# A change to a kernel

A Trainium2 kernel in Tile for eight cores. Each change is traced through the code before it is run; then its result is given, and at the end why.

## The inputs

From the reference program:

~~~python
D_MODEL = 1024
BATCH = 1
SEQ = 512
DEPTH = 1
CHUNK = 64
N_LEFT_CHUNKS = 8
BAND = (N_LEFT_CHUNKS + 1) * CHUNK
HEAD_DIM = 64
N_HEADS_A = 8
N_HEADS_B = 8
WIDTH_A = N_HEADS_A * HEAD_DIM
WIDTH_B = N_HEADS_B * HEAD_DIM
POOL_WINDOWS = (2, 4, 8, 16)
N_POOL_GROUPS = len(POOL_WINDOWS)
POOL_GROUP_DIM = D_MODEL // 8
WIDTH_C = N_POOL_GROUPS * POOL_GROUP_DIM
N_BRANCHES = 3
MAX_REL_DIST = 2 * CHUNK
REL_TABLE = MAX_REL_DIST + CHUNK
D_FF = 2816
CONV_WIDTH = 3
Q_BLOCK = 128
EPS = 1e-6
IN_SIZES = (WIDTH_A, WIDTH_A, WIDTH_A, WIDTH_B, WIDTH_B, WIDTH_B, WIDTH_C,
            N_BRANCHES * D_MODEL)
IN_COLS = sum(IN_SIZES)
IN_SPLITS = [int(v) for v in np.cumsum(IN_SIZES)[:-1]]
kernel_name = "hybrid_chunk_causal_gated_branches"
_drawn_inputs = setup_float32
def setup_float32(seed: int = 0) -> dict:
    key = jax.random.key(0)
    ks = jax.random.split(key, 20)
    f32 = jnp.float32
    n = lambda k, shape, s: jax.random.normal(k, shape, f32) * s
    L = DEPTH
    return {
        "x": n(ks[0], (BATCH, SEQ, D_MODEL), 1.0),
        "norm_mix": 1.0 + n(ks[1], (L, D_MODEL), 0.05),
        "w_in": n(ks[2], (L, D_MODEL, IN_COLS), D_MODEL ** -0.5),
        "b_gate": n(ks[3], (L, N_BRANCHES * D_MODEL), 0.1),
        "q_norm_a": 1.0 + n(ks[4], (L, HEAD_DIM), 0.05),
        "k_norm_a": 1.0 + n(ks[5], (L, HEAD_DIM), 0.05),
        "rel_bias_a": n(ks[6], (L, N_HEADS_A, REL_TABLE), 0.5),
        "w_pool": n(ks[7], (L, N_POOL_GROUPS, POOL_GROUP_DIM, POOL_GROUP_DIM), POOL_GROUP_DIM ** -0.5),
        "pool_scale": 1.0 + n(ks[8], (L, WIDTH_C), 0.1),
        "w_branch_a": n(ks[9], (L, WIDTH_A, D_MODEL), WIDTH_A ** -0.5),
        "w_branch_b": n(ks[10], (L, WIDTH_B, D_MODEL), WIDTH_B ** -0.5),
        "w_branch_c": n(ks[11], (L, WIDTH_C, D_MODEL), WIDTH_C ** -0.5),
        "w_out": n(ks[12], (L, D_MODEL, D_MODEL), D_MODEL ** -0.5),
        "norm_ffn": 1.0 + n(ks[13], (L, D_MODEL), 0.05),
        "w_up": n(ks[14], (L, D_MODEL, 2 * D_FF), D_MODEL ** -0.5),
        "conv_w": n(ks[15], (L, CONV_WIDTH, 2 * D_FF), CONV_WIDTH ** -0.5),
        "conv_b": n(ks[16], (L, 2 * D_FF), 0.02),
        "w_down": n(ks[17], (L, D_FF, D_MODEL), D_FF ** -0.5),
    }
def setup_float32(seed=0):
    import zlib
    import numpy as np
    out = dict(_drawn_inputs(seed))
    spreads = {}
    factors = {'q_norm_a': 8.0, 'k_norm_a': 8.0, 'conv_b': 4.229}
    for name, (base, spread) in spreads.items():
        noise = np.random.default_rng([zlib.crc32(name.encode()), seed]).standard_normal(out[name].shape)
        drawn = base * np.exp(spread * noise) if base else spread * noise
        out[name] = __import__('jax').numpy.asarray(drawn.astype(out[name].dtype))
    for name, factor in factors.items():
        out[name] = (out[name] * factor).astype(out[name].dtype)
    return out
def setup_inputs():
    return {k: jnp.asarray(v).astype(jnp.bfloat16) for k, v in setup_float32(0).items()}
~~~

## The kernel

This version passes the check below.

~~~python
import contextlib
import ml_dtypes
import numpy as np
import concourse.bass as bass
from concourse import mybir
from concourse.replica_groups import get_cc_xor_peer_info
AF = mybir.ActivationFunctionType
ALU = mybir.AluOpType
AX = mybir.AxisListType
BF = mybir.dt.bfloat16
FH = mybir.dt.float16
F32 = mybir.dt.float32
ALL = ("core_a", "core_b", "hbm")
G = [list(range(8))]
S = 512
D = 1024
EPS = 1e-6
FT = ((0, 128), (128, 128), (256, 96))
def input_shard_spec():
    return {
        "rel_bias_a": (None, ALL, None),
        "b_gate": (None, ALL),
        "pool_scale": (None, ALL),
        "w_down": (None, None, ALL),
    }
def _consts():
    n = np.arange(128)
    eye = (n[:, None] == n[None, :]).astype(np.float32)
    anti = (n[:, None] == 127 - n[None, :]).astype(np.float32)
    tri = np.where(n[:, None] >= n[None, :], -8.0, 0.0)
    strict = np.where(n[:, None] >= n[None, :], -1e30, 0.0)
    chunk = np.where((n[:, None] < 64) & (n[None, :] >= 64), -1e30, 0.0)
    return eye.astype(ml_dtypes.bfloat16), np.concatenate([anti, tri, strict, chunk], 1).astype(ml_dtypes.bfloat16)
def _bands():
    out = np.zeros((8, 128, 384), np.float32)
    t = np.arange(128)
    for c in range(8):
        win = (2, 4, 8, 16)[c // 2]
        for blk, first in ((0, True), (1, False)):
            cnt = np.minimum(t + 1, win) if first else np.full(128, win)
            inside = (t[:, None] <= t[None, :]) & (t[:, None] > t[None, :] - win)
            out[c, :, blk * 128:(blk + 1) * 128] = inside / cnt[None, :] - np.eye(128)
        out[c, :, 256:384] = ((t[:, None] - 128) > t[None, :] - win) / win
    return out.astype(np.float16)
def kernel(tc, ins, outs):
    nc = tc.nc
    out = outs[0]
    pid = nc.partition_id()
    eye, csts = _consts()
    eye_d = nc.inline_tensor(eye, "kc_eye")
    cst_d = nc.inline_tensor(csts, "kc_consts")
    band_d = nc.inline_tensor(_bands(), "kc_bands")
    ET = mybir.EngineType
    def mm(o, l, r, start=True, stop=True):
        return nc.tensor.matmul(o, l, r, start=start, stop=stop)
    with tc.sbuf_pool(name="sb", bufs=1) as sb, tc.psum_pool(name="ps", bufs=4) as psp, \
            tc.tile_pool(name="dr", bufs=1, space=bass.MemoryType.DRAM) as dr, \
            tc.sbuf_pool(name="wk", bufs=2) as wk, \
            tc.manual_schedule(engines={ET.PE, ET.Activation, ET.DVE, ET.SP, ET.Pool}):
        def pg(shape, dt=F32):
            return psp.tile(shape, dt, name="bank_g", tag="g")
        def pz(shape, dt=F32):
            return psp.tile(shape, dt, name="bank_z", tag="z")
        x = ins["x"]
        w_in = ins["w_in"][0].rearrange("(t p) c -> p t c", p=128)
        nc.scalar.preload_act_table_set("natural_log_exp_and_others")
        xt = sb.tile([128, 4, D], BF, name="xt", tag="big0")
        rows1 = sb.tile([8, 128], BF, name="rows1")
        idb = sb.tile([128, 128], BF, name="idb")
        cst = sb.tile([128, 512], BF, name="cst")
        band = sb.tile([128, 384], FH, name="band")
        wqkv = sb.tile([128, 8, 3, 2, 64], BF, name="wqkv")
        wu = sb.tile([128, 8, 128], BF, name="wu")
        wg = sb.tile([128, 8, 384], BF, name="wg")
        erow = sb.tile([1, 192], BF, name="erow")
        erel = sb.tile([1, 512], FH, name="erel")
        rows = sb.tile([128, 128], BF, name="rows")
        ext = dr.tile([1, 512], FH, name="ext")
        hk = sb.tile([128, 256], FH, name="hk")
        wp = sb.tile([128, 128], BF, name="wp")
        crow = sb.tile([128, 352], BF, name="crow")
        xo = sb.tile([128, D], BF, name="xo")
        def ldw(xx):
            for br in range(2):
                nc.sync.dma_start(out=wqkv[:, :, xx, br, :],
                                  in_=w_in[:, :, bass.ds(pid * 64 + (br * 1536 + xx * 512), 64)])
        nc.gpsimd.dma_start(out=rows1[:], in_=ins["norm_mix"][0].rearrange("(t p) -> t p", p=128))
        nc.gpsimd.dma_start(out=erow[:], in_=ins["rel_bias_a"][0])
        nc.gpsimd.memset(rows[:], 0.0)
        nc.gpsimd.dma_start(out=rows[0:1, 0:64], in_=ins["q_norm_a"][:, :])
        nc.gpsimd.dma_start(out=rows[1:2, 0:64], in_=ins["k_norm_a"][:, :])
        nc.gpsimd.dma_start(out=rows[2:3, 0:64], in_=ins["pool_scale"][:, :])
        nc.gpsimd.dma_start(out=rows[3:6, :], in_=ins["b_gate"][0].rearrange("(t p) -> t p", p=128))
        nc.gpsimd.dma_start(out=rows[6:14, :], in_=ins["norm_ffn"][0].rearrange("(t p) -> t p", p=128))
        nc.gpsimd.memset(erel[:], 0.0)
        nc.gpsimd.tensor_tensor(erel[0:1, 64:256], erow[:], erow[0:1, 191:192].broadcast_to([1, 192]), ALU.subtract)
        nc.gpsimd.dma_start(out=ext[:], in_=erel[:])
        fin = [sb.tile([128, 8, 128], BF, name=f"fin{b}") for b in range(4)]
        def ldx(i):
            nc.sync.dma_start(out=xt[:, i, :], in_=x[0, 128 * i:128 * (i + 1), :])
        ldx(0)
        nc.sync.dma_start(out=idb[:], in_=eye_d[:, :])
        for i in range(1, 4):
            ldx(i)
        ldw(0)
        ldw(1)
        nc.sync.dma_start(out=cst[:], in_=cst_d[:, :])
        ldw(2)
        nc.sync.dma_start(out=wu[:], in_=w_in[:, :, bass.ds((pid // 2) * 128 + 3072, 128)])
        e0 = ext[0:1, 0:256]
        nc.sync.dma_start(out=hk[:], in_=bass.AP(tensor=e0.tensor, offset=e0.offset, ap=[[1, 128], [1, 256]]))
        for h in range(2):
            nc.sync.dma_start(out=wg[:, 4 * h:4 * h + 4], in_=w_in[:, 4 * h:4 * h + 4, bass.ds(pid * 384 + 3584, 384)])
        nc.sync.dma_start(out=band[:], in_=band_d[bass.ds(pid, 1), :, :].rearrange("o p c -> p (o c)"))
        nc.sync.dma_start(out=wp[:, 0:64], in_=ins["w_pool"][0, bass.ds(pid // 2, 1), :, bass.ds((pid % 2) * 64, 64)]
                          .rearrange("o c e -> c (o e)"))
        fill = sb.tile([128, 640], BF, name="fill")
        nc.vector.memset(fill[:, 0:128], -8.0)
        nc.vector.memset(fill[:, 384:640], 1.0)
        eps = sb.tile([128, 1], F32, name="eps")
        nc.vector.memset(eps[:], EPS)
        nc.vector.memset(fill[:, 128:256], 0.0)
        nc.vector.memset(fill[0:64, 128:192], 1.0 / 64)
        nc.vector.memset(fill[64:128, 192:256], 1.0 / 64)
        nc.vector.memset(fill[:, 256:384], 1.0 / 1024)
        I = idb[:]
        J = cst[:, 0:128]
        TRI = cst[:, 128:256]
        STRICT = cst[:, 256:384]
        CHUNK = cst[:, 384:512]
        NEG8 = fill[:, 0:128]
        ON64 = fill[:, 128:256]
        ON1K = fill[:, 256:384]
        ONE = fill[:, 384:640]
        def warm(n, cols=512):
            for _ in range(n):
                wps = pg([128, 512])
                mm(wps[:, 0:cols], fill[:, 0:128], fill[:, 0:cols])
        warm(3)
        hT = sb.tile([128, 8, S], FH, name="hT", tag="big1")
        qps = pg([128, S])
        kps = pg([128, S])
        ss = sb.tile([128, 4], F32, name="ss")
        rs = sb.tile([128, 4], F32, name="rs")
        rhl = sb.tile([128, 4], FH, name="rhl")
        rbs = sb.tile([128, S], F32, name="rbs")
        vec1 = sb.tile([128, 8], F32, name="vec1")
        tps = {}
        def stage_a(i):
            junk = wk.tile([128, D], BF, name="junk", bufs=1)
            nc.scalar.activation(junk[:], xt[:, i, :], AF.Square, scale=1.0 / 32, accum_out=ss[:, i:i + 1])
        def stage_t(i):
            tps[i] = [pz([128, 4, 128], BF) for _ in range(2)] if i == 0 else [pz([128, 8, 128], BF)]
            for k in range(8):
                t = tps[i][k // 4] if i == 0 else tps[i][0]
                nc.tensor.transpose(t[:, k % 4 if i == 0 else k, :], xt[:, i, 128 * k:128 * k + 128], I)
        def stage_e(i):
            n = 8 // len(tps[i])
            for j, t in enumerate(tps[i]):
                nc.vector.tensor_tensor(hT[:, n * j:n * j + n, 128 * i:128 * i + 128], t[:],
                                        vec1[:, n * j:n * j + n].unsqueeze(2).broadcast_to([128, n, 128]), ALU.mult)
        def stage_q(i, xx, dst):
            sl = slice(128 * i, 128 * i + 128)
            for k in range(8):
                mm(dst[:, sl], wqkv[:, k, xx], hT[:, k, sl], k == 0, k == 7)
        vp1 = pg([128, 8])
        mm(vp1[:], rows1[:], idb[0:8, 0:8])
        nc.vector.tensor_copy(vec1[:], vp1[:])
        for i in range(4):
            stage_a(i)
            stage_t(i)
            stage_e(i)
        nc.scalar.activation(rs[:], ss[:], AF.Ln, bias=eps[:])
        nc.scalar.activation(rs[:], rs[:], AF.Exp, scale=-0.5)
        qa = sb.tile([128, S], FH, name="qa")
        ka = sb.tile([128, S], FH, name="ka")
        nc.gpsimd.memset(wp[:, 64:128], 0.0)
        nc.gpsimd.memset(qa[64:128, :], 0.0)
        nc.gpsimd.memset(ka[64:128, :], 0.0)
        nc.gpsimd.tensor_copy(rhl[:], rs[:])
        nc.gpsimd.memset(crow[:], 0.0)
        nc.gpsimd.memset(xo[64:128, :], 0.0)
        for b in range(4):
            nc.gpsimd.memset(fin[b][:], 0.0)
        for i in range(3):
            stage_q(i, 0, qps)
        for i in range(2):
            stage_q(i, 1, kps)
        stage_q(3, 0, qps)
        rb = pg([128, S])
        for i in range(4):
            mm(rb[:, 128 * i:128 * i + 128], rhl[:, i:i + 1].broadcast_to([128, 128]), I)
        nc.scalar.copy(rbs[:], rb[:])
        for i in (2, 3):
            stage_q(i, 1, kps)
        qsc = sb.tile([128, S], FH, name="qsc")
        ksc = sb.tile([64, S], FH, name="ksc")
        kz = sb.tile([128, S], FH, name="kz")
        nc.gpsimd.memset(kz[0:64, :], 0.0)
        nc.vector.tensor_tensor(qsc[:], qps[:], rbs[:], ALU.mult)
        nc.vector.tensor_tensor(kz[64:128], kps[64:128], rbs[64:128], ALU.mult)
        nc.vector.tensor_tensor(ksc[:], kps[0:64], rbs[0:64], ALU.mult)
        vp = pz([128, 16])
        mm(vp[:], rows[:], I[:, 0:16])
        vec = sb.tile([128, 16], F32, name="vec")
        nc.vector.tensor_copy(vec[:], vp[:])
        gffn = vec[:, 6:14]
        nbg = sb.tile([128, 3], F32, name="nbg")
        nc.gpsimd.tensor_scalar_mul(nbg[:], vec[:, 3:6], 0.5)
        psc = sb.tile([64, 1], F32, name="psc")
        nc.gpsimd.tensor_scalar_mul(psc[:], vec[0:64, 2:3], 0.5)
        gq = sb.tile([64, 1], F32, name="gq")
        nc.gpsimd.tensor_scalar_mul(gq[:], vec[0:64, 0:1], 0.125)
        gk = vec[0:64, 1:2]
        wb = []
        for n, nm in enumerate(("w_branch_c", "w_branch_b", "w_branch_a")):
            t = sb.tile([128, 4, D], BF, name=f"wb{n}")
            src = ins[nm][0].rearrange("(p j) d -> p j d", j=4)
            for h in range(2):
                nc.sync.dma_start(out=t[:, 2 * h:2 * h + 2], in_=src[:, 2 * h:2 * h + 2])
            wb.append(t)
        nc.sync.dma_start(out=xo[0:64], in_=x[0, bass.ds(pid * 64, 64), :])
        nc.sync.dma_start(out=crow[0:6, :],
                          in_=ins["conv_w"][0].rearrange("j (h c) -> h j c", h=2)[:, :, bass.ds(pid * 352, 352)])
        nc.sync.dma_start(out=crow[6:8, :],
                          in_=ins["conv_b"][0].rearrange("(h c) -> h c", h=2)[:, bass.ds(pid * 352, 352)])
        wo = sb.tile([128, 8, D], BF, name="wo")
        for h in range(4):
            nc.sync.dma_start(out=wo[:, 2 * h:2 * h + 2, :],
                              in_=ins["w_out"][0, 256 * h:256 * h + 256, :].rearrange("(t p) d -> p t d", p=128))
        w_up = ins["w_up"][0].rearrange("(t p) c -> p t c", p=128)
        sq = sb.tile([128, S], BF, name="sq")
        rr = sb.tile([128, S], F32, name="rr")
        zs, zc, sp, ws = {}, {}, {}, {}
        def W(j):
            return S - 128 * j
        def z_mm(j):
            mm(zs[j][:, 0:W(j)], kz[:, 128 * j:128 * j + 128], qsc[:, 128 * j:S], True, False)
        def z_mask(j, last):
            mm(zs[j][:, 0:128], I, STRICT, False, last)
        def b_z(js):
            for j in js:
                zs[j] = pz([128, S])
                z_mm(j)
            for j in js:
                z_mask(j, True)
        def b_min(j):
            zc[j] = wk.tile([128, S], F32, name="zc", tag="f32w", bufs=5)
            nc.vector.tensor_scalar_min(zc[j][:, 0:W(j)], zs[j][:, 0:W(j)], 320.0)
        def b_e(j):
            nc.scalar.activation(zc[j][:, 0:W(j)], zc[j][:, 0:W(j)], AF.Exp, scale=0.125)
        def b_l(j):
            nc.scalar.activation(zc[j][:, 0:W(j)], zc[j][:, 0:W(j)], AF.Ln, bias=1.0)
        def b_sp(j):
            sp[j] = sb.tile([128, S], BF, name=f"sp{j}")
            nc.vector.scalar_tensor_tensor(sp[j][:, 0:W(j)], zs[j][:, 0:W(j)], 0.125, zc[j][:, 0:W(j)],
                                           ALU.mult, ALU.max)
        def b_c(j):
            z_mask(j, False)
            mm(zs[j][:, 0:W(j)], TRI, sp[j][:, 0:W(j)], False, j == 3)
            for jj in range(j + 1, 4):
                mm(zs[j][:, 128 * (jj - j):W(j)], NEG8, sp[jj][:, 0:W(jj)], False, jj == 3)
        def b_w(j):
            ws[j] = sb.tile([128, S], BF, name=f"w{j}")
            nc.scalar.activation(ws[j][:, 0:W(j)], zs[j][:, 0:W(j)], AF.Exp, scale=0.125)
        st, pm, pts = {}, {}, {}
        def a_s(i):
            n = 128 * (i + 1)
            st[i] = pg([128, S])
            s_ = st[i]
            mm(s_[:, 0:n], qa[:, 128 * i:128 * i + 128], ka[:, 0:n], True, False)
            mm(s_[:, 128 * i:n], hk[:, 0:128], J, False, False)
            if i > 0:
                mm(s_[:, 128 * (i - 1):128 * i], hk[:, 128:256], J, False, False)
            mm(s_[:, 128 * i + 64:n], I, CHUNK[:, 64:128], False, True)
        nms, sms = {}, {}
        def a_max(i):
            nms[i] = wk.tile([128, 1], F32, name="nm", bufs=4)
            nc.vector.tensor_reduce(nms[i][:], st[i][:, 0:128 * (i + 1)], AX.X, ALU.max, negate=True)
        def a_exp(i):
            n = 128 * (i + 1)
            pm[i] = wk.tile([128, S], BF, name="p", bufs=4)
            sms[i] = wk.tile([128, 1], F32, name="sm", bufs=4)
            nc.scalar.activation(pm[i][:, 0:n], st[i][:, 0:n], AF.Exp, bias=nms[i][:], accum_out=sms[i][:])
        def a_nrm(i):
            n = 128 * (i + 1)
            nc.vector.reciprocal(sms[i][:], sms[i][:])
            nc.vector.tensor_scalar_mul(pm[i][:, 0:n], pm[i][:, 0:n], sms[i][:])
        def a_t(i, pool, copy):
            pt = pool([128, 4, 128], BF)
            for j in range(i + 1):
                nc.tensor.transpose(pt[:, j, :], pm[i][:, 128 * j:128 * j + 128], I)
            pts[i] = wk.tile([128, 4, 128], BF, name="pts", bufs=4)
            copy(pts[i][:, 0:i + 1], pt[:, 0:i + 1])
        def a_pv(i):
            for j in range(i + 1):
                mm(oap[:, 128 * i:128 * i + 128], vv[:, j, :], pts[i][:, j, :], j == 0, j == i)
        gt = sb.tile([128, 3, S], BF, name="gt")
        gps = {}
        def g_mm(b, k0, k1):
            if k0 == 0:
                gps[b] = pg([128, S])
            for k in range(k0, k1):
                mm(gps[b][:], wg[:, k, 128 * b:128 * b + 128], hT[:, k, :], k == 0, k == 7)
        gsc = sb.tile([128, 3, S], FH, name="gsc")
        def g_r(b):
            nc.vector.tensor_tensor(gsc[:, b, :], gps[b][:], rbs[:], ALU.mult)
        def g_t(b):
            nc.scalar.activation(gt[:, b, :], gsc[:, b, :], AF.Tanh, scale=0.5, bias=nbg[:, b:b + 1])
        def xchg(dst, src, stream, **kw):
            with tc.collective(replica_groups=G, shared_outs=[dst], sems=1, stream=stream) as cc:
                (recv,) = cc.sems
                inc = cc.remote_dma_broadcast_einops(dst, src, remote_sem=recv, **kw)
                cc.wait_inc(recv, inc, acquire=[dst])
        vv = sb.tile([128, 4, 128], BF, name="vv")
        uu = sb.tile([128, 4, 128], BF, name="uu")
        def v_mm(ps, i, w):
            sl = slice(128 * i, 128 * i + 128)
            for k in range(8):
                mm(ps[:, i, :], hT[:, k, sl], w(k), k == 0, k == 7)
        def v_w(k):
            return wqkv[:, k, 2]
        def u_w(k):
            return wu[:, k, :]
        oc = sb.tile([64, S], BF, name="oc")
        oa = sb.tile([64, S], BF, name="oa")
        ob = sb.tile([128, S], BF, name="ob")
        pl = sb.tile([128, S], BF, name="pl")
        gr = sb.tile([128, 8, 3, 64], BF, name="gr")
        okt = [sb.tile([128, 4, 64], BF, name=f"okt{n}") for n in range(3)]
        class Sends:
            def __init__(self, dsts, stream):
                self.stack = contextlib.ExitStack()
                self.cc = self.stack.enter_context(
                    tc.collective(replica_groups=G, shared_outs=dsts, sems=len(dsts) + 1, stream=stream))
                self.srcs = []
            def send(self, dst, src, **kw):
                cc = self.cc
                sem = cc.sems[len(self.srcs)]
                inc = cc.remote_dma_broadcast_einops(dst, src, remote_sem=sem, local_sem=cc.sems[-1], **kw)
                cc.wait_inc(sem, inc, acquire=[dst])
                self.srcs.append(src)
            def close(self):
                n = len(self.srcs) * nc.gpsimd.remote_dma_broadcast_local_sem_inc
                self.cc.wait_inc(self.cc.sems[-1], n, acquire_for_writing=self.srcs, block_collective=True)
                self.stack.close()
        x2b = sb.tile([128, 8, 64], BF, name="x2b")
        h2c = sb.tile([128, 4, S + 2], FH, name="h2c")
        nc.gpsimd.memset(h2c[:, :, 0:2], 0.0)
        us = [sb.tile([128, S + 2], FH, name=f"us{n}") for n in range(2)]
        for n in range(2):
            nc.gpsimd.memset(us[n][:, 0:2], 0.0)
        h2f = [sb.tile([128, 4, S + 2], FH, name=f"h2p{h}") for h in range(2)]
        for h in range(2):
            nc.gpsimd.memset(h2f[h][:, :, 0:2], 0.0)
        h2p = [t[:, :, 2:S + 2] for t in h2f]
        r2a = sb.tile([128, 8, 64], FH, name="r2a")
        x2r = sb.tile([128, 8, 64], BF, name="x2r")
        mid = Sends([o[:] for o in okt] + [gr[:, :, 0:2], gr[:, :, 2],
                                           h2p[0][:, 0:1], h2p[0][:, 1:2], h2p[0][:, 2:4], h2p[1][:, 0:2], h2p[1][:, 2:4], r2a[:], x2r[:]], "m")
        def o_send(n, o):
            mid.send(okt[n][:], o.rearrange("p (c s) -> p c s", c=8), rearrange="R (p j) S s -> S (R p) j s",
                     sizes={"p": 16})
        vps = pg([128, 4, 128])
        nc.scalar.activation(sq[0:64, :], qsc[0:64, :], AF.Square)
        nc.scalar.activation(sq[64:128, :], ksc[0:64, :], AF.Square)
        v_mm(vps, 0, v_w)
        v_mm(vps, 1, v_w)
        b_z((3, 2, 1, 0))
        sps = pg([128, S])
        mm(sps[:], ON64, sq[:])
        v_mm(vps, 2, v_w)
        v_mm(vps, 3, v_w)
        ups = pg([128, 4, 128])
        for i in range(4):
            v_mm(ups, i, u_w)
        b_min(3)
        b_min(2)
        b_min(1)
        b_min(0)
        nc.scalar.activation(rr[:], sps[:], AF.Ln, bias=eps[:])
        nc.scalar.activation(rr[:], rr[:], AF.Exp, scale=-0.5)
        b_e(3)
        b_e(2)
        b_l(3)
        b_l(2)
        nc.vector.scalar_tensor_tensor(qa[0:64, :], qsc[0:64, :], gq[:], rr[0:64, :], ALU.mult, ALU.mult)
        nc.vector.scalar_tensor_tensor(ka[0:64, :], ksc[0:64, :], gk, rr[64:128, :], ALU.mult, ALU.mult)
        b_e(1)
        b_e(0)
        b_l(1)
        b_l(0)
        for i in range(4):
            nc.vector.tensor_scalar_mul(vv[:, i, :], vps[:, i, :], rs[:, i:i + 1])
        b_sp(3)
        b_sp(2)
        a_s(3)
        a_s(2)
        a_max(3)
        a_max(2)
        g_mm(0, 0, 4)
        z_mm(3)
        z_mm(2)
        b_c(3)
        b_c(2)
        a_exp(3)
        a_exp(2)
        b_sp(1)
        b_sp(0)
        for i in range(4):
            nc.scalar.activation(uu[:, i, :], ups[:, i, :], AF.Copy, scale=rs[:, i:i + 1])
        a_s(1)
        a_s(0)
        g_mm(0, 4, 8)
        z_mm(1)
        z_mm(0)
        b_c(1)
        b_c(0)
        a_max(1)
        a_max(0)
        b_w(3)
        b_w(2)
        a_exp(1)
        a_exp(0)
        b_w(1)
        b_w(0)
        g_r(0)
        a_nrm(3)
        a_nrm(2)
        a_nrm(1)
        a_nrm(0)
        nc.scalar.preload_act_table_set("silu_and_others")
        g_t(0)
        g_mm(1, 0, 8)
        g_r(1)
        g_t(1)
        ops_ = pz([128, S])
        for j in range(4):
            mm(ops_[:, 128 * j:S], vv[:, j, :], ws[j][:, 0:W(j)], j == 0, j == 3)
        nc.vector.tensor_scalar_mul(ob[64:128], ops_[64:128], 0.5)
        o_send(1, ob[64:128])
        mid.send(gr[:, :, 0:2], gt[:, 0:2].rearrange("p b (c s) -> p b c s", c=8), rearrange="R p b S s -> S p R b s")
        pp = pg([128, S])
        for i in range(4):
            sl = slice(128 * i, 128 * i + 128)
            mm(pp[:, sl], uu[:, i, :], band[:, 0:128] if i == 0 else band[:, 128:256], True, i == 0)
            if i:
                mm(pp[:, sl], uu[:, i - 1, :], band[:, 256:384], False, True)
        nc.scalar.copy(pl[:], pp[:])
        cv = sb.tile([128, 3, 8], F32, name="cv")
        FS = (slice(0, 256, 2), slice(1, 256, 2), slice(256, 352))
        for i, (o, n) in enumerate(FT):
            cp = pz([128, 8])
            mm(cp[0:n, :], crow[:, FS[i]], I[:, 0:8])
            nc.scalar.copy(cv[0:n, i, :], cp[0:n, :])
        wug = sb.tile([128, 8, 352], BF, name="wug")
        wuv = sb.tile([128, 8, 352], BF, name="wuv")
        def ldu(w_, c0, h):
            hs_ = slice(4 * h, 4 * h + 4)
            nc.gpsimd.memset(w_[0:1, hs_, 0:1], 0.0)
            nc.sync.dma_start(out=w_[:, hs_], in_=w_up[:, hs_, bass.ds(pid * 352 + c0, 352)])
        g_mm(2, 0, 4)
        mp = pg([128, S])
        mm(mp[:], wp[:], pl[:])
        nc.vector.tensor_scalar_mul(oc[:], mp[0:64], psc[:])
        o_send(0, oc[:])
        ldu(wug, 0, 0)
        a_t(0, pg, nc.scalar.copy)
        a_t(1, pg, nc.scalar.copy)
        a_t(2, pz, nc.vector.tensor_copy)
        a_t(3, pz, nc.vector.tensor_copy)
        g_mm(2, 4, 8)
        g_r(2)
        g_t(2)
        mid.send(gr[:, :, 2], gt[:, 2].rearrange("p (c s) -> p c s", c=8), rearrange="R p S s -> S p R s")
        oap = psp.tile([128, S], F32, name="oap", tag="z")
        for i in range(4):
            a_pv(i)
        nc.vector.tensor_scalar_mul(oa[:], oap[0:64], 0.5)
        o_send(2, oa[:])
        ldu(wug, 0, 1)
        ldu(wuv, 2816, 0)
        ldu(wuv, 2816, 1)
        gv = gr[:].rearrange("p r b s -> p (r b) s")
        ys = {}
        def y_mm(n, t0, t1):
            y = pg([128, t1 - t0, 64])
            for t in range(t0, t1):
                for j in range(4):
                    mm(y[:, t - t0, :], wb[n][:, j, 128 * t:128 * t + 128], okt[n][:, j, :], j == 0, j == 3)
            return y
        x2q = []
        def xo_mm(q):
            x2q.append(pz([128, 2, 64]))
            for t in range(2):
                c0 = 256 * q + 128 * t
                mm(x2q[q][:, t, :], xo[:, c0:c0 + 128], I[:, 0:64], t == 0, False)
        for q in range(3):
            xo_mm(q)
        parts = {}
        for n, b in ((1, 1), (0, 2)):
            y = [y_mm(n, 0, 8)] if n == 1 else [y_mm(n, 0, 4), y_mm(n, 4, 8)]
            m_ = sb.tile([128, 8, 64], BF, name=f"m{n}")
            parts[n] = m_
            ys[n] = y
            if n == 1:
                xo_mm(3)
        mt = sb.tile([128, 8, 64], BF, name="mt")
        m_ = sb.tile([128, 8, 64], BF, name="m2")
        lo, hi = slice(0, 4), slice(4, 8)
        ya = {h: y_mm(2, h.start, h.stop) for h in (lo, hi)}
        def gate_mul(dst, n, b, h, y):
            nc.vector.scalar_tensor_tensor(dst[:, h], gv[:, 8 * b + h.start:8 * b + h.stop, :], 1.0, y, ALU.add, ALU.mult)
        P, Q = parts[1], parts[0]
        gate_mul(P, 1, 1, lo, ys[1][0][:, lo])
        gate_mul(Q, 0, 2, lo, ys[0][0][:])
        gate_mul(P, 1, 1, hi, ys[1][0][:, hi])
        nc.vector.tensor_tensor(P[:, lo], P[:, lo], Q[:, lo], ALU.add)
        gate_mul(m_, 2, 0, lo, ya[lo][:])
        nc.vector.tensor_tensor(mt[:, lo], P[:, lo], m_[:, lo], ALU.add)
        gate_mul(Q, 0, 2, hi, ys[0][1][:])
        gate_mul(m_, 2, 0, hi, ya[hi][:])
        nc.vector.tensor_tensor(P[:, hi], P[:, hi], Q[:, hi], ALU.add)
        nc.vector.tensor_tensor(mt[:, hi], P[:, hi], m_[:, hi], ALU.add)
        for k0 in (0, 4):
            for q in range(4):
                for t in range(2):
                    c0 = 256 * q + 128 * t
                    for k in range(k0, k0 + 4):
                        mm(x2q[q][:, t, :], wo[:, k, c0:c0 + 128], mt[:, k, :], False, k == 7 and t == 1)
        sq2 = sb.tile([128, 8, 64], BF, name="sq2")
        nc.scalar.preload_act_table_set("natural_log_exp_and_others")
        for q in range(4):
            x2g = sb.tile([128, 2, 64], FH, name=f"x2g{q}")
            gf = gffn[:, 2 * q:2 * q + 2].unsqueeze(2).broadcast_to([128, 2, 64])
            nc.vector.tensor_tensor(x2g[:], x2q[q][:], gf, ALU.mult)
            for a, b in ((0, 1), (1, 2)) if q == 0 else ((0, 2),):
                c0 = 2 * (q % 2)
                mid.send(h2p[q // 2][:, c0 + a:c0 + b].rearrange("p t (c s) -> p t c s", c=8), x2g[:, a:b],
                        repeat="R p t s -> S p t R s")
            nc.scalar.activation(sq2[:, 2 * q:2 * q + 2], x2q[q][:], AF.Square)
        s2 = pg([128, 64])
        for t in range(8):
            mm(s2[:], ON1K, sq2[:, t, :], t == 0, t == 7)
        r2 = sb.tile([128, 64], F32, name="r2")
        r2b = sb.tile([128, 64], FH, name="r2b")
        nc.scalar.activation(r2[:], s2[:], AF.Ln, bias=eps[:])
        nc.scalar.activation(r2b[:], r2[:], AF.Exp, scale=-0.5)
        mid.send(r2a[:], r2b[:], repeat="R p s -> S p R s")
        for q in range(4):
            nc.scalar.copy(x2b[:, 2 * q:2 * q + 2], x2q[q][:])
        nc.scalar.preload_act_table_set("silu_and_others")
        mid.send(x2r[:], x2b[:], rearrange="R p S s -> S p R s")
        wdx = sb.tile([128, 8, 3, 2, 64], BF, name="wdx", tag="wqkv")
        wdx = wdx[:].rearrange("p t x b c -> p (t x b c)")
        wd = wdx[:, 0:2048].rearrange("p (r i c) -> p r i c", r=8, i=2)
        wd2 = wdx[:, 2048:2816].rearrange("p (j c) -> p j c", j=6)
        wdv = ins["w_down"][0].rearrange("(r f) c -> r f c", f=352)
        wdt = (wd[:, :, 0, :], wd[:, :, 1, :], wd2)
        nc.gpsimd.memset(wdx[:, 0:2816:128], 0.0)
        nc.sync.dma_start(out=wdx[:, 0:2048].rearrange("p (r c) -> p r c", r=8),
                          in_=wdv[:, 0:256, :].rearrange("r (p i) c -> p r (i c)", i=2))
        for r in range(8):
            nc.sync.dma_start(out=wdx[16 * r:16 * r + 16, 2048:2816],
                              in_=wdv[r, 256:352, :].rearrange("(p j) c -> p (j c)", j=6))
        mid.close()
        r2v = r2a[:].rearrange("p r s -> p (r s)")
        ag0 = sb.tile([128, 2, 8, 256], BF, name="ag0", tag="big0")
        ag1 = sb.tile([128, 2, 8, 256], BF, name="ag1", tag="big1")
        ag2 = sb.tile([128, 2, 6, 256], BF, name="ag2", tag="wb0")
        agh = {(i, h): t[:, h] for i, t in enumerate((ag0, ag1, ag2)) for h in range(2)}
        ac = Sends(list(agh.values()) + [f[:] for f in fin], "a")
        fo = [sb.tile([128, 128], BF, name=f"fo{b}") for b in range(4)]
        def up0():
            up = [pg([128, S]) for _ in range(2)]
            for k in range(8):
                for wt, u in zip((wug, wuv), up):
                    mm(u[:], wt[:, k, FS[0]], h2p[k // 4][:, k % 4, :], k == 0, k == 7)
            return up
        h2z = [h2f[0], h2c]
        def scale(h, h0):
            eng = nc.gpsimd if h and h0 else nc.vector
            eng.tensor_tensor(h2z[h][:, :, h0 + 2:h0 + 258], h2p[h][:, :, h0:h0 + 256],
                              r2v[:, h0:h0 + 256].unsqueeze(1).broadcast_to([128, 4, 256]), ALU.mult)
        def evac0(h0):
            for u, p in zip(us, up):
                nc.vector.tensor_tensor(u[:, h0 + 2:h0 + 258], p[:, h0:h0 + 256], r2v[:, h0:h0 + 256], ALU.mult)
        def upx(i, s0, pool):
            n = FT[i][1]
            pair = []
            for wt in (wug, wuv):
                u = pool([128, S])
                for k in range(8):
                    mm(u[0:n, 0:258], wt[:, k, FS[i]], h2z[k // 4][:, k % 4, s0:s0 + 258], k == 0, k == 7)
                pair.append(u)
            return pair
        def work(name, dt=FH, bufs=2):
            return wk.tile([128, 256], dt, name=name, bufs=bufs)
        class Glu:
            def __init__(self, i, pair, dst):
                self.i, self.pair, self.dst, self.n = i, pair, dst, FT[i][1]
                self.c, self.cf = {}, {}
            def w(self, half, j):
                return cv[0:self.n, self.i, 3 * half + j:3 * half + j + 1]
            def b(self, half):
                return cv[0:self.n, self.i, 6 + half:7 + half]
            def a(self, half, j):
                return self.pair[half][:, j:j + 256]
            def base(self, half):
                self.c[half] = work(f"c{half}")
                nc.scalar.activation(self.c[half][0:self.n], self.a(half, 2), AF.Identity, scale=self.w(half, 2),
                                     bias=self.b(half))
            def gate_act(self):
                self.base(0)
                self.t1 = work("ta0")
                nc.scalar.activation(self.t1[0:self.n], self.a(0, 1), AF.Copy, scale=self.w(0, 1))
            def gate_dve(self, eng):
                n = self.n
                t0, cf = work("tb0"), work("cf0")
                nc.vector.scalar_tensor_tensor(t0[0:n], self.a(0, 0), self.w(0, 0), self.t1[0:n], ALU.mult, ALU.add)
                eng.tensor_tensor(cf[0:n], t0[0:n], self.c[0][0:n], ALU.add)
                self.cf[0] = cf
            def silu(self):
                self.sg = work("sg")
                nc.scalar.activation(self.sg[0:self.n], self.cf[0][0:self.n], AF.Silu)
            def pool_base(self):
                self.c[1] = work("c1")
                nc.gpsimd.tensor_scalar(self.c[1][0:self.n], self.a(1, 2), self.w(1, 2), self.b(1), ALU.mult, ALU.add)
            def val(self):
                n = self.n
                t0, cf = work("tb1"), work("cf1")
                nc.vector.scalar_tensor_tensor(t0[0:n], self.a(1, 1), self.w(1, 1), self.c[1][0:n], ALU.mult, ALU.add)
                nc.vector.scalar_tensor_tensor(cf[0:n], self.a(1, 0), self.w(1, 0), t0[0:n], ALU.mult, ALU.add)
                self.cf[1] = cf
            def out(self):
                n = self.n
                act = work("act", BF, 6)
                nc.vector.tensor_tensor(act[0:n], self.sg[0:n], self.cf[1][0:n], ALU.mult)
                if self.i == 2:
                    ac.send(self.dst, act[0:n], repeat="R (p j) s -> S (R p) j s", sizes={"p": 16})
                else:
                    ac.send(self.dst, act[0:n], repeat="R p s -> S p R s")
        def down(i, b, last=None):
            for r in range(6 if i == 2 else 8):
                a_ = agh[i, b // 2][:, r, 128 * (b % 2):128 * (b % 2) + 128]
                mm(dps[b][:], a_, wdt[i][:, r, :], False, last is not None and r == 5)
            if last:
                last(fo[b][:], dps[b][:])
        up = up0()
        scale(0, 0)
        scale(0, 256)
        scale(1, 0)
        evac0(0)
        gl = [Glu(0, [u[:, 256 * h:256 * h + 258] for u in us], agh[0, h]) for h in range(2)]
        gl[0].pool_base()
        scale(1, 256)
        evac0(256)
        for g in gl:
            g.gate_act()
        gl[1].pool_base()
        gl[0].gate_dve(nc.vector)
        gl[0].silu()
        gl[0].val()
        gl[1].gate_dve(nc.vector)
        gl[0].out()
        gl[1].val()
        dps = []
        def dp(b, pool):
            dps.append(pool([128, 128]))
            mm(dps[b][:], x2r[:].rearrange("p r s -> p (r s)")[:, 128 * b:128 * b + 128], I, True, False)
            down(0, b)
        for i, h, pool in ((1, 0, pg), (2, 0, pz), (1, 1, pz), (2, 1, pg)):
            n = FT[i][1]
            pair = upx(i, 256 * h, pool)
            if (i, h) == (1, 1):
                dp(0, pg)
                dp(1, pg)
            g = Glu(i, [u[0:n, 0:258] for u in pair], agh[i, h])
            prev = gl[-1]
            g.gate_act()
            prev.silu()
            g.base(1)
            g.gate_dve(nc.vector if (i, h) == (2, 1) else nc.gpsimd)
            prev.out()
            g.val()
            gl.append(g)
        gl[-1].silu()
        cc = ac.cc
        fsem = cc.sems[6:10]
        def p2p(blocks):
            for arm in tc.SwitchCoreId([ET.Pool]):
                chip = arm.logical - arm.logical % 8
                rank = arm.logical % 8
                peer = get_cc_xor_peer_info(arm.logical, rank, node_id_4=arm.node_id_4)
                for b in blocks:
                    cc.remote_dma(fin[b][:, rank, :], fo[b][:], remote_sem=fsem[b], pid=peer.peer_pid,
                                  routing_id=peer.peer_routing_id, dma_engine_mask=peer.peer_dma_mask)
                if rank == 0:
                    total = 0
                    for r in range(8):
                        m = get_cc_xor_peer_info(chip + r, r, node_id_4=arm.node_id_4).peer_dma_mask
                        total += bin(m).count("1")
                    for b in blocks:
                        cc.wait_inc(fsem[b], total, acquire=[fin[b][:]])
        for b in (0, 1):
            down(1, b)
        for b in (0, 1):
            down(2, b, nc.scalar.copy)
        p2p((0, 1))
        gl[-1].out()
        dp(2, pz)
        dp(3, pz)
        for b in (2, 3):
            down(1, b)
        for b in (2, 3):
            down(2, b, nc.vector.tensor_copy)
        p2p((2, 3))
        ac.close()
        for b in range(4):
            nc.sync.dma_start(out=out[0, 128 * b:128 * b + 128, :], in_=fin[b][:].rearrange("p r d -> p (r d)"))
~~~

## The check

Each version is built for the chip and then run in the instruction-level simulator with its race detector on. The run must end, and the outputs must be finite and agree with the reference within bounds. A version can fail by a data race, a semaphore race, a deadlock, NaN or inf, wrong values, a read of memory that it has not written, or a refusal by the build. The simulator fills memory that was never written with NaN and refuses most reads of bytes that still belong to an earlier tile. Tile gives a tile its slot at its first write; tiles of one tag take their slots in the order in which the code first writes them, while other ready work may be reordered; a deadlock over slots is found when the kernel is built.

## Change 1, to the kernel above

~~~diff
--- before.py
+++ after.py
@@ -3,7 +3,6 @@
 import numpy as np
 import concourse.bass as bass
 from concourse import mybir
-from concourse.replica_groups import get_cc_xor_peer_info
 AF = mybir.ActivationFunctionType
 ALU = mybir.AluOpType
 AX = mybir.AxisListType
@@ -71,7 +70,7 @@
         band = sb.tile([128, 384], FH, name="band")
         wqkv = sb.tile([128, 8, 3, 2, 64], BF, name="wqkv")
         wu = sb.tile([128, 8, 128], BF, name="wu")
-        wg = sb.tile([128, 8, 384], BF, name="wg")
+        wg = sb.tile([128, 8, 384], BF, name="wg", tag="wgv")
         erow = sb.tile([1, 192], BF, name="erow")
         erel = sb.tile([1, 512], FH, name="erel")
         rows = sb.tile([128, 128], BF, name="rows")
@@ -356,8 +355,13 @@
         h2p = [t[:, :, 2:S + 2] for t in h2f]
         r2a = sb.tile([128, 8, 64], FH, name="r2a")
         x2r = sb.tile([128, 8, 64], BF, name="x2r")
+        ag0 = sb.tile([128, 2, 8, 256], BF, name="ag0")
+        ag1 = sb.tile([128, 2, 8, 256], BF, name="ag1")
+        ag2 = sb.tile([128, 2, 6, 256], BF, name="ag2")
+        agh = {(i, h): t[:, h] for i, t in enumerate((ag0, ag1, ag2)) for h in range(2)}
         mid = Sends([o[:] for o in okt] + [gr[:, :, 0:2], gr[:, :, 2],
-                                           h2p[0][:, 0:1], h2p[0][:, 1:2], h2p[0][:, 2:4], h2p[1][:, 0:2], h2p[1][:, 2:4], r2a[:], x2r[:]], "m")
+                                           h2p[0][:, 0:1], h2p[0][:, 1:2], h2p[0][:, 2:4], h2p[1][:, 0:2], h2p[1][:, 2:4], r2a[:], x2r[:],
+                                           *agh.values(), *[f[:] for f in fin]], "m")
         def o_send(n, o):
             mid.send(okt[n][:], o.rearrange("p (c s) -> p c s", c=8), rearrange="R (p j) S s -> S (R p) j s",
                      sizes={"p": 16})
@@ -454,7 +458,7 @@
             mm(cp[0:n, :], crow[:, FS[i]], I[:, 0:8])
             nc.scalar.copy(cv[0:n, i, :], cp[0:n, :])
         wug = sb.tile([128, 8, 352], BF, name="wug")
-        wuv = sb.tile([128, 8, 352], BF, name="wuv")
+        wuv = sb.tile([128, 8, 384], BF, name="wuv", tag="wgv")[:, :, 0:352]
         def ldu(w_, c0, h):
             hs_ = slice(4 * h, 4 * h + 4)
             nc.gpsimd.memset(w_[0:1, hs_, 0:1], 0.0)
@@ -563,13 +567,7 @@
         for r in range(8):
             nc.sync.dma_start(out=wdx[16 * r:16 * r + 16, 2048:2816],
                               in_=wdv[r, 256:352, :].rearrange("(p j) c -> p (j c)", j=6))
-        mid.close()
         r2v = r2a[:].rearrange("p r s -> p (r s)")
-        ag0 = sb.tile([128, 2, 8, 256], BF, name="ag0", tag="big0")
-        ag1 = sb.tile([128, 2, 8, 256], BF, name="ag1", tag="big1")
-        ag2 = sb.tile([128, 2, 6, 256], BF, name="ag2", tag="wb0")
-        agh = {(i, h): t[:, h] for i, t in enumerate((ag0, ag1, ag2)) for h in range(2)}
-        ac = Sends(list(agh.values()) + [f[:] for f in fin], "a")
         fo = [sb.tile([128, 128], BF, name=f"fo{b}") for b in range(4)]
         def up0():
             up = [pg([128, S]) for _ in range(2)]
@@ -579,7 +577,7 @@
             return up
         h2z = [h2f[0], h2c]
         def scale(h, h0):
-            eng = nc.gpsimd if h and h0 else nc.vector
+            eng = nc.gpsimd if h0 else nc.vector
             eng.tensor_tensor(h2z[h][:, :, h0 + 2:h0 + 258], h2p[h][:, :, h0:h0 + 256],
                               r2v[:, h0:h0 + 256].unsqueeze(1).broadcast_to([128, 4, 256]), ALU.mult)
         def evac0(h0):
@@ -626,20 +624,27 @@
             def pool_base(self):
                 self.c[1] = work("c1")
                 nc.gpsimd.tensor_scalar(self.c[1][0:self.n], self.a(1, 2), self.w(1, 2), self.b(1), ALU.mult, ALU.add)
+            def tap1(self):
+                self.v1 = work("ta1")
+                nc.scalar.activation(self.v1[0:self.n], self.a(1, 1), AF.Copy, scale=self.w(1, 1))
             def val(self):
                 n = self.n
                 t0, cf = work("tb1"), work("cf1")
-                nc.vector.scalar_tensor_tensor(t0[0:n], self.a(1, 1), self.w(1, 1), self.c[1][0:n], ALU.mult, ALU.add)
-                nc.vector.scalar_tensor_tensor(cf[0:n], self.a(1, 0), self.w(1, 0), t0[0:n], ALU.mult, ALU.add)
+                if self.i == 0:
+                    nc.vector.scalar_tensor_tensor(t0[0:n], self.a(1, 1), self.w(1, 1), self.c[1][0:n], ALU.mult, ALU.add)
+                    nc.vector.scalar_tensor_tensor(cf[0:n], self.a(1, 0), self.w(1, 0), t0[0:n], ALU.mult, ALU.add)
+                else:
+                    nc.vector.scalar_tensor_tensor(t0[0:n], self.a(1, 0), self.w(1, 0), self.v1[0:n], ALU.mult, ALU.add)
+                    nc.vector.tensor_tensor(cf[0:n], t0[0:n], self.c[1][0:n], ALU.add)
                 self.cf[1] = cf
             def out(self):
                 n = self.n
                 act = work("act", BF, 6)
                 nc.vector.tensor_tensor(act[0:n], self.sg[0:n], self.cf[1][0:n], ALU.mult)
                 if self.i == 2:
-                    ac.send(self.dst, act[0:n], repeat="R (p j) s -> S (R p) j s", sizes={"p": 16})
+                    mid.send(self.dst, act[0:n], repeat="R (p j) s -> S (R p) j s", sizes={"p": 16})
                 else:
-                    ac.send(self.dst, act[0:n], repeat="R p s -> S p R s")
+                    mid.send(self.dst, act[0:n], repeat="R p s -> S p R s")
         def down(i, b, last=None):
             for r in range(6 if i == 2 else 8):
                 a_ = agh[i, b // 2][:, r, 128 * (b % 2):128 * (b % 2) + 128]
@@ -648,12 +653,12 @@
                 last(fo[b][:], dps[b][:])
         up = up0()
         scale(0, 0)
+        scale(1, 0)
+        scale(1, 256)
         scale(0, 256)
-        scale(1, 0)
         evac0(0)
         gl = [Glu(0, [u[:, 256 * h:256 * h + 258] for u in us], agh[0, h]) for h in range(2)]
         gl[0].pool_base()
-        scale(1, 256)
         evac0(256)
         for g in gl:
             g.gate_act()
@@ -680,41 +685,28 @@
             g.gate_act()
             prev.silu()
             g.base(1)
+            g.tap1()
             g.gate_dve(nc.vector if (i, h) == (2, 1) else nc.gpsimd)
             prev.out()
             g.val()
             gl.append(g)
         gl[-1].silu()
-        cc = ac.cc
-        fsem = cc.sems[6:10]
-        def p2p(blocks):
-            for arm in tc.SwitchCoreId([ET.Pool]):
-                chip = arm.logical - arm.logical % 8
-                rank = arm.logical % 8
-                peer = get_cc_xor_peer_info(arm.logical, rank, node_id_4=arm.node_id_4)
-                for b in blocks:
-                    cc.remote_dma(fin[b][:, rank, :], fo[b][:], remote_sem=fsem[b], pid=peer.peer_pid,
-                                  routing_id=peer.peer_routing_id, dma_engine_mask=peer.peer_dma_mask)
-                if rank == 0:
-                    total = 0
-                    for r in range(8):
-                        m = get_cc_xor_peer_info(chip + r, r, node_id_4=arm.node_id_4).peer_dma_mask
-                        total += bin(m).count("1")
-                    for b in blocks:
-                        cc.wait_inc(fsem[b], total, acquire=[fin[b][:]])
+        def fin_send(b):
+            mid.send(fin[b][:], fo[b][:], repeat="R p d -> S p R d")
         for b in (0, 1):
             down(1, b)
         for b in (0, 1):
             down(2, b, nc.scalar.copy)
-        p2p((0, 1))
+        fin_send(0)
         gl[-1].out()
+        fin_send(1)
         dp(2, pz)
         dp(3, pz)
         for b in (2, 3):
             down(1, b)
         for b in (2, 3):
             down(2, b, nc.vector.tensor_copy)
-        p2p((2, 3))
-        ac.close()
+            fin_send(b)
+        mid.close()
         for b in range(4):
             nc.sync.dma_start(out=out[0, 128 * b:128 * b + 128, :], in_=fin[b][:].rearrange("p r d -> p (r d)"))
~~~

### Trace

1. The diff, hunk by hunk.
 - The import of `get_cc_xor_peer_info` goes.
 - `wg` gets tag `wgv` (6144 B per partition).
 - `ag0`, `ag1`, `ag2` move up and get tags of their own. `mid` gains six `agh` slices and four `fin` tiles as destinations, so its sems go from 13 to 23.
 - `wuv` becomes `[128, 8, 384]` in tag `wgv`, sliced to 352.
 - The early `mid.close()`, the old `ag` tiles on `big0`, `big1`, `wb0`, and `ac` go.
 - `scale` picks Pool for every `h0 = 256`, and the four calls are reordered.
 - `tap1` (tag `ta1`, 2 x 512 B) is new, `val` branches on `self.i`, and `out` sends through `mid`.
 - `p2p` becomes `fin_send`, and `mid.close()` moves to the end.

2. Names. `get_cc_xor_peer_info` was used only inside `p2p`, which is gone. `ac` appeared in `out`, `cc = ac.cc` and `ac.close()`; all three are replaced or removed. `agh` is built before `mid`, and `fin` far earlier. No dangling name remains.

3. Space: do 22528 B of unshared `ag` tiles fit? Bytes per partition, padded to 32.
 - `xt` 8192, `rows1` 256, `idb` 256, `cst` 1024, `band` 768, `wqkv` 6144, `wu` 2048, `wgv` 6144: 24832.
 - `erow` 384, `erel` 1024, `rows` 256, `hk` 512, `wp` 256, `crow` 704, `xo` 2048, `fin` 8192: 38208.
 - `fill` 1280, `eps` 32, `hT` 8192, `ss`/`rs`/`rhl` 96, `rbs` 2048, `vec1` 32: 49888.
 - `qa`, `ka`, `qsc`, `ksc`, `kz` 5120, small vectors 160, `wb` 24576, `wo` 16384, `sq` 1024, `rr` 2048: 99200.
 - `sp` 4096, `w` 4096, `gt` 3072, `gsc` 3072, `vv`/`uu` 2048, `oc`/`oa`/`ob`/`pl` 4096, `gr` 3072, `okt` 1536: 124288.
 - `x2b` 1024, `h2c` 4128, `us` 2112, `h2p` 8256, `r2a` 1024, `x2r` 1024, `cv` 96, `wug` 5632: 147584.
 - `m0`, `m1`, `m2`, `mt` 4096, `sq2` 1024, `x2g` 1024, `r2`/`r2b` 384, `fo` 1024, `ag` 22528: 177664.
 - `wk`: `junk` 2048, `f32w` 10240, `nm`/`sm` 256, `p` 4096, `pts` 4096, eight work tags 8192, `act` 3072, `ta1` 1024: 33024.
 The total is 210688 B. The Trainium skill's SBUF page gives about 208 KiB usable, so about 2,100 B remain. A separate `wuv` would have made 216320 B, so the shared tag is what makes it fit.

4. Is `wg` finished when `wuv` takes its slot? The last readers of `wg` are the matmuls of `g_mm(2, 4, 8)`. The first write of `wuv` is Pool's `nc.gpsimd.memset(w_[0:1, hs_, 0:1], 0.0)` in `ldu(wuv, 2816, 0)`, after `o_send(2, oa[:])`. That send needs `oa`, which needs `a_pv`, later on PE than `g_mm(2)`. So the slot wait points backwards and cannot close a cycle.
 The memset covers only partition 0, column 0 of each k. The SP load `w_[:, hs_]` contains those elements, so its write-after-write wait follows Pool's memset, which followed the release. The second half has its own strip. Columns 352 to 383 are never read: the slices `FS` end at 352.

5. Do `ag` and `fin` still have an entry handshake? `ac` formerly protected `ag` because its slots held `xt`, `hT` and `wb0`. Those aliases are gone, and no local instruction writes `ag`, as with `okt`. `fin` is zeroed by Pool in `nc.gpsimd.memset(fin[b][:], 0.0)`, issued before `mid` is entered with `fin` in `shared_outs`. No local write to `fin` follows, so opening the collective earlier exposes no later writer.

6. Semaphores of `mid`. Each `send` takes `cc.sems[len(self.srcs)]`. The order is `okt1`, `gr` 0:2, `okt0`, `gr` 2, `okt2`, five `h2p` pieces, `r2a`, `x2r`: indices 0 to 11. Six `out` calls take 12 to 17 and four `fin_send` calls 18 to 21. Index 22 is the local one, and `close` waits for 22 increments. Destination-list order differs from send order, but each `wait_inc` names its own `dst`, and every core runs the same order. No receive semaphore is used twice.

7. With `close` so late, is a source overwritten while being sent? `ob`, `oc`, `oa`, `gt`, the four `x2g`, `r2b`, `x2b` and four `fo` each have a tag of their own. `act` has 6 buffers and exactly 6 outputs: two for i = 0, then (1,0), (2,0), (1,1), (2,1). `wdx` reuses `wqkv`, which is not a source. The early close guarded nothing that is rewritten.

8. `scale`. `h2z[0]` is `h2f[0]`, so half 0 scales in place. `scale(0, 256)` on Pool writes columns 258 to 513, which `up0` reads unscaled through `h2p[0]`; the tracked write-after-read holds Pool until PE finishes. `up0` depends only on received data and weights, so there is no cycle. The operands are fp16 in SBUF, legal for GpSimd.
 `upx` at s0 = 0 reads columns 0 to 257: the zero halo and `scale(., 0)`. At s0 = 256 it reads 256 to 513, from both scales. All are written in code before `upx`.

9. `tap1` and `val`. For i = 1 or 2, `c[1] = w2*a2 + b` from `base(1)`, `v1 = w1*a1`, `t0 = w0*a0 + v1`, and `cf = t0 + c[1]`: the same three taps and bias. For i = 0 the old branch remains, and `tap1` is not called there. The Copy with pointer scale has the form already used by `gate_act`.
 ACT and DVE both read the value bank; Tile serialises two engines on one bank within a tensor. `ta1` on its third use waits for the first `val`, two trips earlier on DVE, so it advances. One product now rounds to fp16, as on the gate side, which is small against the result.

10. `fin_send`. XOR of a core with its own rank made rank 0 the sole receiver. Now `repeat="R p d -> S p R d"` puts rank R's `[128, 128]` into `fin[b][:, R, :]` everywhere, the form already used by `r2a`. Rank 0 gets the same bytes; the other ranks now hold full rows instead of zeros.

11. Tail order. `fin_send(0)` waits for `fo[0]`, which needs `down(2, 0)` and `agh[2, 0]`; Glu (2,0) went out during the (1,1) trip. Pool then sends Glu (2,1), then `fin_send(1)`, which also needs only half 0. `down(1, 2)`, `down(1, 3)`, `down(2, 2)` and `down(2, 3)` need half 1, already sent by then. No core waits for something queued behind its own wait. The final SP reads follow `acquire=[dst]` on each `fin[b]`.

12. Limits outside the printed lines: the descriptor capacity of remote sends and the bodies of `wait_inc` and `tc.collective` are not printed, so nothing is concluded from them.

13. Weighing. No fault was met. The riskiest new access is the load of `wuv` over `wg`, closed by the Pool memset inside `ldu`, which the load must follow. The tightest quantity is space, at 210688 of about 212,800 B. The forecast is that the version will build, end and agree with the reference.

Verdict before the run: it passes the check (chance of passing: 82 in 100).

### Result

The version passed the check.

## Why change 1 passed

A near version deadlocked:

~~~text
concourse.bass_interp.DeadlockException: Deadlock detected!
Tile ag2_387 (needed by I-389, InstRemoteDMABroadcastHostgenTriggerAnt from kernel.py::333) is waiting for a slot of tag 'wb0' of pool 'sb' (bufs=1); all of that tag's slots are held by wb0_341.
If the tiles on a line above must be live at the same time, raise bufs= for their tag or give some of them another tag.
Core 0, ins I-390, InstRegisterAlu from kernel.py::333 deadlocked waiting for instruction I-389, InstRemoteDMABroadcastHostgenTriggerAnt from kernel.py::333 to start in instruction I-390
[cut]
~~~

From that version to this one:

~~~diff
--- before.py
+++ after.py
@@ -71,5 +71,5 @@
         wqkv = sb.tile([128, 8, 3, 2, 64], BF, name="wqkv")
         wu = sb.tile([128, 8, 128], BF, name="wu")
-        wg = sb.tile([128, 8, 384], BF, name="wg")
+        wg = sb.tile([128, 8, 384], BF, name="wg", tag="wgv")
         erow = sb.tile([1, 192], BF, name="erow")
         erel = sb.tile([1, 512], FH, name="erel")
@@ -356,7 +356,7 @@
         r2a = sb.tile([128, 8, 64], FH, name="r2a")
         x2r = sb.tile([128, 8, 64], BF, name="x2r")
-        ag0 = sb.tile([128, 2, 8, 256], BF, name="ag0", tag="big0")
-        ag1 = sb.tile([128, 2, 8, 256], BF, name="ag1", tag="big1")
-        ag2 = sb.tile([128, 2, 6, 256], BF, name="ag2", tag="wb0")
+        ag0 = sb.tile([128, 2, 8, 256], BF, name="ag0")
+        ag1 = sb.tile([128, 2, 8, 256], BF, name="ag1")
+        ag2 = sb.tile([128, 2, 6, 256], BF, name="ag2")
         agh = {(i, h): t[:, h] for i, t in enumerate((ag0, ag1, ag2)) for h in range(2)}
         mid = Sends([o[:] for o in okt] + [gr[:, :, 0:2], gr[:, :, 2],
@@ -459,5 +459,5 @@
             nc.scalar.copy(cv[0:n, i, :], cp[0:n, :])
         wug = sb.tile([128, 8, 352], BF, name="wug")
-        wuv = sb.tile([128, 8, 352], BF, name="wuv")
+        wuv = sb.tile([128, 8, 384], BF, name="wuv", tag="wgv")[:, :, 0:352]
         def ldu(w_, c0, h):
             hs_ = slice(4 * h, 4 * h + 4)
~~~

The easiest place to break is the enlarged `mid`: its destination list now holds `*agh.values()`, yet it is opened before `okt` has been exchanged.

The near version gave `ag2` the tag `wb0`. Its message says `ag2_387`, needed by the remote broadcast trigger I-389, waits for a slot held by `wb0_341`. Tile wb0 is `w_branch_c`; its last readers are the `y_mm(0, ...)` matmuls, which multiply `wb[n]` by `okt[n]`. That `okt[0]` arrives only through `o_send(0, oc[:])`, a send of `mid` itself. The message puts I-389 at `kernel.py::333`. Counted back from the near version's line 356, `r2a = ...`, that is `self.cc = self.stack.enter_context(`, so I-389 belongs to the opening of `mid`, ahead of all its sends, and the slot waits on data that this collective must still deliver. The code gives this cycle and the message confirms the held slot. A collective's destinations must not need a slot that frees only after its own receives.

In the passing version `ag2 = sb.tile([128, 2, 6, 256], BF, name="ag2")` has its own tag, as do `ag0` and `ag1`, so no earlier tile must be released. The 22528 B fit because `wuv` takes the slot of `wg` under `wgv`. That reuse is safe: `wuv` is no destination of `mid`, and `wg` ends with `g_mm(2, 4, 8)`, which needs nothing received.

In the original kernel the early `mid.close()` and a second collective `ac` kept the aliased `ag` tiles out of `mid`.

The trace in hindsight. Step 5 came closest: it saw "Those aliases are gone" and asked about the opening of `mid`, where I-389 stands, but it never followed `wb0` through `y_mm` and `okt[0]` to the send. Step 3's recount holds: 210688 B, about 2,100 B spare, and 216320 B with a separate `wuv`.

Step 6 is false twice. "Six `out` calls take 12 to 17 and four `fin_send` calls 18 to 21": `fin_send(0)` precedes the last `out`, so outs take 12 to 16 and 18, and `fin_send` takes 17, 19, 20, 21. "waits for 22 increments": the code waits for 22 times `remote_dma_broadcast_local_sem_inc`.

Step 10's XOR claim rests on an unprinted function. The pass settles step 12's open builder limits for this build and simulator run; a chip run was not run.

To carry over. When collectives are merged so that one opens earlier with more destination tiles, check each destination's tag: if an older tile holds its slot, trace that tile's last reader and see whether it needs data the same collective must deliver.
